# A change to a kernel

A Trainium2 kernel in raw Bass. Each change is traced through the code before it is run; then its result is given, and at the end why.

## The inputs

From the reference program:

~~~python
D_MODEL = 2048
BATCH = 1
SEQ = 256
DEPTH = 2
HEAD_DIM = 128
DN_HEADS = 6
DN_CONV = 4
DN_CHUNK = 64
POOL_WINDOWS = (2, 4, 8, 16)
POOL_GROUPS = 4
POOL_GROUP_DIM = 128
SWA_HEADS = 6
SWA_KV_HEADS = 2
SWA_WINDOW = 128
SWA_BLOCK = 128
ROPE_THETA = 10000.0
D_FF = 5632
FFN_CONV = 3
NORM_EPS = 1e-6
DN_W = DN_HEADS * HEAD_DIM
POOL_W = POOL_GROUPS * POOL_GROUP_DIM
SWA_W = SWA_HEADS * HEAD_DIM
SWA_KV_W = SWA_KV_HEADS * HEAD_DIM
MIX_W = DN_W + POOL_W + SWA_W
IN_SIZES = (3 * DN_W, DN_W, DN_HEADS, DN_HEADS, POOL_W, SWA_W, SWA_KV_W, SWA_KV_W)
IN_W = int(sum(IN_SIZES))
IN_OFFSETS = tuple(int(v) for v in np.cumsum(IN_SIZES)[:-1])
kernel_name = "hybrid_parallel_heads_deltanet_pool_swa"
_drawn_inputs = setup_inputs
def setup_inputs(seed: int = 0) -> dict:
    key = jax.random.key(seed)
    ks = jax.random.split(key, 24)
    f32 = jnp.float32
    def nrm(k, shape, scale):
        return jax.random.normal(k, shape, f32) * scale
    def gain(k, shape):
        return 1.0 + 0.02 * jax.random.normal(k, shape, f32)
    x = jax.random.normal(ks[0], (BATCH, SEQ, D_MODEL), f32)
    offs = jax.random.randint(ks[1], (BATCH, 1), 0, 1024)
    positions = (offs + jnp.arange(SEQ)[None, :]).astype(jnp.int32)
    dt = jnp.exp(jax.random.uniform(ks[2], (DEPTH, DN_HEADS), f32, math.log(1e-3), math.log(1e-1)))
    return {
        "x": x,
        "positions": positions,
        "norm_mix_pre": gain(ks[3], (DEPTH, D_MODEL)),
        "w_in": nrm(ks[4], (DEPTH, D_MODEL, IN_W), D_MODEL ** -0.5),
        "dn_conv_w": nrm(ks[5], (DEPTH, DN_CONV, 3 * DN_W), DN_CONV ** -0.5),
        "dn_a_log": jnp.log(jax.random.uniform(ks[6], (DEPTH, DN_HEADS), f32, 1.0, 16.0)),
        "dn_dt_bias": dt + jnp.log(-jnp.expm1(-dt)),
        "dn_norm_w": gain(ks[7], (DEPTH, HEAD_DIM)),
        "pool_w": nrm(ks[8], (DEPTH, POOL_GROUPS, POOL_GROUP_DIM, POOL_GROUP_DIM), POOL_GROUP_DIM ** -0.5),
        "pool_scale": gain(ks[9], (DEPTH, POOL_W)),
        "swa_sinks": nrm(ks[10], (DEPTH, SWA_HEADS), 1.0),
        "w_out": nrm(ks[11], (DEPTH, MIX_W, D_MODEL), MIX_W ** -0.5),
        "norm_mix_post": gain(ks[12], (DEPTH, D_MODEL)),
        "norm_ffn_pre": gain(ks[13], (DEPTH, D_MODEL)),
        "ffn_w_up": nrm(ks[14], (DEPTH, D_MODEL, 2 * D_FF), D_MODEL ** -0.5),
        "ffn_conv_w": nrm(ks[15], (DEPTH, FFN_CONV, 2 * D_FF), FFN_CONV ** -0.5),
        "ffn_conv_b": nrm(ks[16], (DEPTH, 2 * D_FF), 0.01),
        "ffn_w_down": nrm(ks[17], (DEPTH, D_FF, D_MODEL), D_FF ** -0.5),
        "norm_ffn_post": gain(ks[18], (DEPTH, D_MODEL)),
    }
def setup_inputs(seed=0):
    import zlib
    import numpy as np
    out = dict(_drawn_inputs(seed))
    spreads = {}
    factors = {'dn_norm_w': 3.948, 'pool_scale': 3.342, 'ffn_conv_b': 4.825, 'norm_ffn_post': 3.385}
    for name, (base, spread) in spreads.items():
        noise = np.random.default_rng([zlib.crc32(name.encode()), seed]).standard_normal(out[name].shape)
        drawn = base * np.exp(spread * noise) if base else spread * noise
        out[name] = jnp.asarray(drawn.astype(out[name].dtype))
    for name, factor in factors.items():
        out[name] = (out[name] * factor).astype(out[name].dtype)
    return out
~~~

## The kernel

This version passes the check below. Parts that the changes do not touch are left out, as marked.

~~~python
from contextlib import ExitStack
import concourse.bass as bass
import itertools
import numpy as np
from concourse import mybir
F32 = mybir.dt.float32
F32R = mybir.dt.float32r
I32 = mybir.dt.int32
ALU = mybir.AluOpType
ACT = mybir.ActivationFunctionType
AX = mybir.AxisListType
P = 128
D = 2048
T = 256
TT = T // P
KT = D // P
DEPTH = 2
HD = 128
DN_H = 6
DN_TILES = 3 * DN_H
DN_TAPS = 4
CH = 64
NG = 3
WINDOWS = (2, 4, 8, 16)
NPOOL = 4
# ... lines 26 to 39 left out
NBA = 2 * DN_H
# ... lines 41 to 48 left out
HEAD = [(COL_SK, 40), (COL_SV, 42), (COL_SQ, 0), (COL_SQ + 256, 2), (COL_SQ + 512, 4)]
# ... lines 50 to 65 left out
TURNED = tuple([(a, 0), (b, 0)] + [(bank, n) for bank in rest for n in range(2)]
               for a, b, rest in ((1, 0, (5, 6, 7, 3, 4, 6, 7)), (0, 4, (3, 6, 7, 1, 5, 6, 7))))
# ... lines 68 to 76 stand in the diff
SUMS_SWA = {3: (0, 1), 5: (1, 0), 7: (1, 1)}
SUMS_FULL = {1: (0, 0), 2: (0, 1), 5: (1, 0), 6: (1, 1), 8: (2, 0), 11: (3, 0), 15: (3, 1)}
# ... lines 79 to 81 left out
R_PRE, R_FFN, R_DNC, R_PS = 0, KT, 2 * KT, 2 * KT + DN_TAPS * DN_TILES
R_DNW = R_PS + NPOOL
R_ONE = R_DNW + 1
R_FC = R_ONE
R_FB = R_FC + FFN_TAPS * 2 * FT
# ... lines 87 to 93 stand in the diff
C_INVF = C_COR + NPOOL * 16
C_SGN = C_INVF + 1
C_IDP = C_SGN + 1
C_ALL = C_IDP + CH
def constants():
    c = np.zeros((P, C_ALL), np.float32)
    i, j = np.arange(P)[:, None], np.arange(P)[None, :]
# ... lines 101 to 112 stand in the diff
    c[:, C_SWA + 2 * P:C_SWA + 3 * P] = np.where(j <= i, 0, far)
    for g, w in enumerate(WINDOWS):
# ... lines 115 to 119 left out
def trunk(nc, a, out):
    with ExitStack() as ctx:
        def sb(name, shape, dt=F32):
            return ctx.enter_context(nc.sbuf_tensor(name, shape, dt))
        used = {}
        def sem(name):
            if name not in used:
                used[name] = ctx.enter_context(nc.semaphore(name))
            return used[name]
# ... lines 129 to 140 left out
        scr = sb("scratch", [P, 18, 512])
        const = sb("const", [P, C_ALL])
        cos_t = sb("cos_t", [P, T])
        sin_t = sb("sin_t", [P, T])
        par_all = sb("par", [P, DEPTH, R_ALL])
# ... lines 146 to 153 stand in the diff
        soft = sb("soft", [P, 4, REP, 2])
        mhalf = sb("mhalf", [P, 16])
        inv_rms = sb("inv_rms", [P, T])
        scaled = sb("scaled", [P, 2, 2, T])
        gate_half = scaled[:, 0, 0, :]
        ps = ctx.enter_context(nc.psum_tensor("ps", [P, 8, 512], F32))
        ident = const[:, C_ID:C_ID + P]
# ... lines 161 to 167 stand in the diff
        squares = scr[:, 12:16, :]
        y_ab = scr[:, 16:18, :].rearrange("p a (b n) -> p a b n", b=2)
        half = scr[:, 0:2, :].rearrange("p a (b n) -> p a b n", b=2)
        summed = scr[:, 2:4, :].rearrange("p a (b n) -> p a b n", b=2)
        (q_s, k_s, v_s, z_s, attn, _, _, kbeg, kdec, vb, pw, resid, u_m, e1, e2, vs, gb, eg_row) = (
            scr[:, i, :] for i in range(18))
# ... lines 174 to 186 stand in the diff
            return ps[:, banks[0]:banks[1] + 1, 0:2 * CH]
        def four_times(mask):
            return mask.unsqueeze(1).broadcast_to([P, 4, CH])
        def places(i, c):
            n = (5 - 2 * c) * CH
            flat_scr = scr[:, :, :].rearrange("p a n -> p (a n)")[:, i * 512 + CH * c:i * 512 + CH * c + 2 * n]
# ... lines 193 to 200 stand in the diff
        rows1 = act_t[:, T_DN, :].rearrange("p (l n) -> p l n", l=DEPTH)
        rows2 = act_t[:, T_DN + 1:T_DN + 4, :].rearrange("p a n -> p (a n)").rearrange("p (l b n) -> p l b n", l=DEPTH, b=3)
# ... lines 203 to 205 left out
        def mats(ap):
            return ap.rearrange("p (m n) -> p m n", m=4)
        def over(vec4):
            return vec4.unsqueeze(2).broadcast_to([P, 4, P])
# ... lines 210 to 221 left out
        def at(l):
# ... lines 223 to 246 left out
        def hold(eng, s, value):
            eng.wait_ge(s, value)
            eng.sem_inc(sem("passed"), 1)
# ... lines 250 to 271 left out
        def gates_act(act, l):
            act.wait_ge(sem("gate_x"), l + 1)
            act.activation(gtmp[:, 1], gtmp[:, 0], ACT.Abs).then_inc(sem("gate_abs"), 1)
# ... lines 275 to 278 left out
            act.drain()
            act.activation(gtmp[:, 1], gtmp[:, 1], ACT.Ln, bias=1.0).then_inc(sem("gate_ln"), 1)
# ... lines 281 to 289 stand in the diff
            act.activation(v_tok, ps[:, 2, 0:T], ACT.Copy).then_inc(sem("v_tok_ready"), 1)
            more(0)
# ... lines 292 to 298 left out
            act.activation(soft[:, 2], soft[:, 2], ACT.Exp).then_inc(sem("exps_done"), 1)
# ... lines 300 to 316 left out
        def silu_qkv(act, l, g, ahead=0, parts=(0, 1, 2)):
            bufs = ((0, T_QKV), (1, T_QKV + DN_H), (2, T_QKV + 2 * DN_H))
            hold(act, sem("dn_tapped"), l * 9 + 3 * g + (3 * ahead + parts[-1] + 1))
            for dst, t0 in (bufs[i] for i in parts):
                two = act_t[:, bass.ds(2 * g + (2 * ahead + t0), 2), :].rearrange("p a (t c n) -> p a t c n", t=2, c=2)
                act.activation(places(dst, 0), two[:, :, :, 0, :], ACT.Silu)
                act.activation(places(dst, 1), two[:, :, :, 1, :], ACT.Silu).then_inc(sem("dn_silued"), 1)
        def delta_act(act, l, g, more, begin, ahead, last=False):
            v = l * NG + g + 1
# ... lines 326 to 334 stand in the diff
                           ACT.Silu).then_inc(sem("dn_silued"), 1)
# ... lines 336 to 350 stand in the diff
                act.wait_ge(sem("inv_ready"), 6 * v - 5 + k)
                for c in range(2):
                    act.activation(inv_far[CH * (1 - c):CH * (2 - c)], by_half(inv)[CH * c:CH * (c + 1), 1], ACT.Copy)
                act.wait_ge(sem("residual"), 5 * v - 4 + k)
                act.activation(by_half(resid), two_banks(RESID_BANKS), ACT.Copy).then_inc(sem("resid_copied"), 1)
                if k == 0:
                    begin(0)
# ... lines 358 to 383 stand in the diff
            dve.tensor_tensor(gtmp[:, 0], ba[:, :, DN_H:NBA].rearrange("p t h -> p h t"),
                              heads_all[:, l, 1, :].unsqueeze(2).broadcast_to([P, DN_H, TT]), ALU.add)
            dve.drain().then_inc(sem("gate_x"), 1)
        def gates_dve(dve, l):
# ... lines 388 to 395 left out
            dve.scalar_tensor_tensor(gate[:, 0], gtmp[:, 0], -1.0,
                                     heads_all[:, l, 0, :].unsqueeze(2).broadcast_to([P, DN_H, TT]), ALU.mult, ALU.mult)
# ... lines 398 to 406 stand in the diff
            q3 = act_t[:, T_SQ + 3 * kv:T_SQ + 3 * kv + 3, :]
# ... lines 408 to 416 left out
            dve.tensor_tensor(roped, roped, rope_x, ALU.add).then_inc(sem("roped"), 1)
# ... lines 418 to 461 left out
        def delta_dve(dve, l, g, more, sums, taps, windowed=None):
            v = l * NG + g + 1
            last = windowed is not None
# ... lines 465 to 467 left out
            G, GC, BETA, EG, KD = (gate_g[:, i, :] for i in range(5))
            dve.tensor_copy(mats(gb), over(G)).then_inc(sem("g_spread"), 1)
# ... lines 470 to 480 left out
            dve.tensor_tensor(vec[:, 6, :], vec[:, 6, :], vec[:, 2, :], ALU.mult)
# ... lines 482 to 507 stand in the diff
            dve.drain()
            dve.tensor_tensor(packed(low_m), four_times(ident_p), packed(pw), ALU.subtract)
            dve.wait_ge(sem("n_turned"), v)
            dve.tensor_tensor(packed(inv), packed(ps[:, 5, :]), four_times(ident_p),
                              ALU.add).then_inc(sem("inv_ready"), 1)
            if last:
                sums(0, 1)
# ... lines 515 to 521 stand in the diff
                    taps(0, (k,))
                dve.wait_ge(sem("inv_product"), 5 * v - 4 + k)
                dve.scalar_tensor_tensor(by_half(inv), by_half(inv), 2.0, two_banks(STEP_BANKS), ALU.mult,
                                         ALU.subtract).then_inc(sem("inv_ready"), 1)
                dve.drain()
# ... lines 527 to 593 stand in the diff
            v = l * SWA_KV + kv + 1
# ... lines 595 to 606 left out
            if kv == 0:
                hold(pe, sem("gate_exp"), l + 1)
# ... lines 609 to 616 left out
            for i in range(REP):
                bank, c = 6 + i // 2, (i % 2) * T
                pt = prob_t[:, i, :]
                pe.matmul(ps[:, bank, c:c + P], v_tok[:, 0:P], pt[:, 0:P], start=i != 1, stop=True,
                          skip_group_check=True)
                pe.matmul(ps[:, bank, c + P:c + T], v_tok[:, 0:P], pt[:, P:2 * P], start=False, stop=False,
                          skip_group_check=True)
# ... lines 624 to 627 left out
        def pool_pe(pe, l):
            pe.wait_ge(sem("pooled"), l + 1)
            pe.wait_ge(sem("pool_w_in"), 16 * (l + 1))
            for g in range(NPOOL):
                ins = pe.matmul(ps[:, 3 + 3 * (g // 2), (g % 2) * T:(g % 2 + 1) * T], pool_w[:, g, :],
# ... lines 633 to 643 stand in the diff
                        cols = slice(m * P + CH * c, m * P + CH * (c + 1))
# ... lines 645 to 655 stand in the diff
            def residuals():
# ... lines 657 to 663 left out
            def products():
                for h in range(2):
                    for t in range(2):
                        for c in range(2):
                            m, of = 2 * t + h, rows(c ^ t)
                            right = inv_far[of, CH * h:CH * (h + 1)] if t else chunk(inv, c)[:, m, :]
                            ins = pe.matmul(ps[rows(c), STEP_BANKS[t], CH * h:CH * (h + 1)], packed(resid)[of, m, :],
                                            right, start=h == 0, stop=True, skip_group_check=True)
# ... lines 672 to 687 left out
            if begin:
# ... lines 689 to 698 stand in the diff
                                    start=m == 0, stop=True, skip_group_check=True)
# ... lines 700 to 712 stand in the diff
                more(fill["residual"][k])
                hold(pe, sem("resid_copied"), 5 * v - 4 + k)
# ... lines 715 to 760 stand in the diff
                tail()
            pe.wait_ge(sem("o_ready"), v)
            turn(7, o_m).then_inc(sem("o_turned"), 1)
# ... lines 764 to 781 left out
        def _(sp):
# ... lines 783 to 786 left out
            def first_pair(s):
                dst, src = raw_a[:, 1, 4 * s:4 * s + 4, :], w_in[0, :, 4 * s:4 * s + 4, HEAD[0][0]:HEAD[0][0] + 256]
                if s < 3:
                    sp.dma_start(dst, src).then_inc(sem(f"first_in{s}"), 16)
                else:
                    sp.dma_start(dst, src).then_inc(landed[1], 16)
# ... lines 793 to 795 left out
            def pair(l, q, j, dst, src):
                sp.wait_ge(lo_done, l * SUBS + 8 * j + (4 * q if q < 3 else 4 * q + 4))
                sp.dma_start(dst, src).then_inc(landed[slot(l, q)], 16)
# ... lines 799 to 804 left out
            def post_weights(l, name):
                sp.dma_start(w_post.rearrange("p a n -> p (a n)"),
                             a[name][at(l), :].broadcast_to([P, D])).then_inc(sem("post_w_in"), 16)
            for l in range(DEPTH):
                sp.wait_ge(sem("mixed"), l + 1)
                if l == 0:
                    sp.dma_start(gw[:, 0:KT * NBA].rearrange("p (k n) -> p k n", n=NBA),
                                 w_in[0, :, :, COL_BA:COL_BA + NBA]).then_inc(sem("first_gw"), 16)
                    form_a(l, 2, 0, w_in, HEAD[1][0])
                    sp.dma_start(const[:, C_U:C_ALL], a["consts"][:, C_U:C_ALL]).then_inc(sem("const_in"), 16)
                    form_a(l, 3, 0, w_in, HEAD[2][0])
                    sp.dma_start(scr[:, 0, 0:T].bitcast(I32),
                                 a["positions"].broadcast_to([P, T])).then_inc(sem("pos_in"), 16)
                    for d, v in param_loads(1)[0] + param_loads(0)[1] + param_loads(1)[1]:
                        sp.dma_start(d, v).then_inc(sem("params_in"), 16)
                sp.dma_start(pool_w[:], a["pool_w"][at(l)].rearrange("l g c d -> (l c) g d")).then_inc(sem("pool_w_in"), 16)
                if l > 0:
                    sp.wait_ge(lo_done, (l - 1) * SUBS + 12)
                    sp.dma_start(gw[:, 0:KT * NBA].rearrange("p (k n) -> p k n", n=NBA),
                                 w_in[l, :, :, COL_BA:COL_BA + NBA]).then_inc(sem("gates_in"), 16)
# ... lines 825 to 861 left out
        def _(pool):
            pool.memset(mhalf[:], -0.5).then_inc(sem("mhalf_set"), 1)
            pool.wait_ge(sem("mhalf_set"), 1)
            def root(dst, src, n, of, value, done):
                pool.wait_ge(sem(of), value)
                pool.tensor_tensor(dst, src, mhalf[:, 0:n], ALU.pow).then_inc(sem(done), 1)
# ... lines 868 to 871 left out
            def windows(l):
                hold(pool, sem("evacuated"), l * A_PAIRS + (N_IN + 2))
                hold(pool, sem("uw_done"), NG * l + NG)
# ... lines 875 to 879 left out
                for i in range(1, NPOOL):
                    src, dst = win[i % 2], win[(i + 1) % 2]
# ... lines 882 to 901 left out
        def _(act):
# ... lines 903 to 925 left out
            def pre_norm(l, f, col, blocks=range(8), sums=True):
                later = {1: (0, 0), 2: (0, 1), 3: (0, 2), 4: (0, 3), 5: (1, 0), 6: (1, 1)}
                for b in blocks:
                    for k in (2 * b, 2 * b + 1):
                        if k < 2 or k % 2 == 0:
                            act.wait_ge(sem("h_turned"), turned_count(l, f, k))
                        act.activation(h_hi[:, k, :], turned(f, k), ACT.Copy,
                                       scale=par_all[:, l, col + k:col + k + 1]).then_inc(sem("h_hi_done"), 1)
# ... lines 934 to 938 left out
            def post_norm(l, f, hi_next):
                q_last = P_DOWN + N_DOWN - 1 if f else P_OUT + N_OUT - 1
                def square(t, c):
# ... lines 942 to 947 left out
                    bank = bank_of(f, t, c)
# ... lines 949 to 976 left out
            for l in range(DEPTH):
# ... lines 978 to 1013 left out
                    def more(*places):
                        for n in places:
                            hi_part(l, q + (n + 4) // 4, j, n % 4)
                            if n in halves_at:
                                pair, i = halves_at[n]
                                tile_half(l, q + pair, j, i)
                    return more
                def conv_begin(q, tile, count):
                    act.wait_ge(sem("conv_scaled"), l * 9 + count)
                    for i in range(2):
                        ins = act.activation(act_t[:, bass.ds(tile + (T_QKV + i), 1), :].rearrange("p a n -> p (a n)"),
                                             scaled[:, q % 2, i, :], ACT.Copy,
                                             scale=par_all[:, l, bass.ds(tile + (R_DNC + 3 * DN_TILES + i), 1)])
# ... lines 1027 to 1098 left out
        def _(dve):
# ... lines 1100 to 1190 left out
            def between(l, f):
                def late(t, c):
                    update(l, f, t, c)
# ... lines 1194 to 1256 left out
            for l in range(DEPTH):
# ... lines 1258 to 1260 left out
                def rows(q):
                    return ps[:, q % 2, :].rearrange("p (a n) -> p a n", a=2)
# ... lines 1263 to 1317 left out
                    def more(*places):
                        for n in places:
                            lo_part(l, q + (n + 4) // 4, j, n % 4)
                            if n in sums_at:
                                sums(*sums_at[n])
# ... lines 1323 to 1336 left out
                for kv in range(SWA_KV):
# ... lines 1338 to 1343 left out
                    def taps(i, some=(1, 2, 3)):
                        if 0 <= 2 * kv + i < 3:
                            conv_taps(q + i, 0, DN_H * (2 * kv + i), 2 * kv + i + 1, some)
                    swa_dve(dve, l, kv, more_of(q, 0, SUMS_SWA, sums), sums, taps)
                hold(dve, sem("gate_exp"), l + 1)
                with dve.Fori(0, NG - 1) as g:
# ... lines 1350 to 1355 left out
                    def taps(i, some=(1, 2, 3)):
                        conv_taps(P_GROUP + 4 + i, 2 * g, 2 * g + (DN_H * i + 2), 3 * g + (4 + i), some)
# ... lines 1358 to 1388 left out
                def taps(l, j, ab):
                    dve.wait_ge(sem("half_out"), l * N_UP + 2 * j + (ab + 1))
                    dve.tensor_tensor(summed[:, ab], up_pair(ab, 0), half[:, ab],
                                      ALU.add).then_inc(sem("evacuated"), 1)
                    dve.drain()
                    dve.tensor_tensor(summed[:, ab], summed[:, ab], inv_pair, ALU.mult)
                    dve.drain()
                    for i in range(2):
                        dve.tensor_scalar(y_ab[:, ab, i, :], summed[:, ab, i, :],
                                          par_all[:, l, bass.ds(2 * j + (R_FC + 2 * 2 * FT + ab * FT + i), 1)],
                                          par_all[:, l, bass.ds(2 * j + (R_FB + ab * FT + i), 1)], ALU.mult, ALU.add)
                    for k in range(1, FFN_TAPS):
                        dve.drain()
                        for i in range(2):
                            y = y_ab[:, ab, i, k:T]
                            ins = dve.scalar_tensor_tensor(
                                y, summed[:, ab, i, 0:T - k],
                                par_all[:, l, bass.ds(2 * j + (R_FC + (2 - k) * 2 * FT + ab * FT + i), 1)], y,
                                ALU.mult, ALU.add)
                    if ab == 0:
                        ins.then_inc(sem("gate_tapped"), 1)
# ... lines 1410 to 1434 left out
        def _(pe):
# ... lines 1436 to 1448 left out
            def up_high(q, s, kk, i):
                k, c = 4 * s + kk, 256 * kk + 128 * i
                pe.matmul(ps[:, up_bank(q - P_UP, i), :], w_hi[:, own(q, s), c:c + P],
                          h_both[:, k, :, :].rearrange("p a n -> p (a n)"), start=k == 0, stop=False,
                          skip_group_check=True)
# ... lines 1454 to 1474 left out
            def quarter_a(l, q, j, s, kk):
# ... lines 1476 to 1482 left out
                for n in (2 * kk, 2 * kk + 1):
# ... lines 1484 to 1486 left out
                    ins = pe.matmul(ps[:, i, 0:T], w_lo[:, s, cols], h_hi[:, k, :], start=False, stop=True,
                                    skip_group_check=True)
# ... lines 1489 to 1681 left out
                    def more(count):
                        for n in itertools.islice(left, int(2 * count)):
                            quarter_a(l, q + n // 16, j, n // 4 % 4, n % 4)
# ... lines 1685 to 1692 left out
                    def more(count):
                        for n in itertools.islice(left, int(2 * count)):
                            if n < 32:
                                quarter_a(l, P_POOL + n // 16, 0, n // 4 % 4, n % 4)
                            else:
                                out_quarter(l, (n - 32) // 4, n // 2 % 2, n % 2)
# ... lines 1699 to 1732 left out
~~~

## The check

Each version is built for the chip and then run in the instruction-level simulator with its race detector on. The run must end, and the outputs must be finite and agree with the reference within bounds. A version can fail by a data race, a semaphore race, a deadlock, NaN or inf, wrong values, a read of memory that it has not written, or a refusal by the build. The simulator fills memory that was never written with NaN and refuses most reads of bytes that still belong to an earlier tile.

## Change 1, to the kernel above

~~~diff
--- before.py
+++ after.py
@@ -68,9 +68,9 @@
 ALL_PLACES = {n: n for n in range(16)}
 FILL_SWA = dict(scores=8, turned=4, out=4)
 FILL_FULL = dict(turned=8, normed=2, products=2, n_turned=1, residual=(1, 1, 1, 1, 1), step=(1, 1, 1, 1, 2), uw=2,
-                 states=(0.5, 0.5, 0.5, 0.5), steps=(0.5, 0.5, 0.5), out=2.5, end=0)
+                 added=1.5, state=1, ws=1, out=2.5, end=0)
 FILL_LAST = dict(turned=7, normed=2, products=2, n_turned=1, residual=(1, 1, 1, 1, 1), step=(1, 1, 1, 1, 1), uw=2,
-                 states=(0.5, 0.5, 0.5, 0.5), steps=(0.5, 0.5, 0.5), out=2.5, end=2)
+                 added=1.5, state=1, ws=1, out=2.5, end=2)
 HALVES_SWA = {1: (0, 0), 3: (0, 1), 5: (1, 0), 7: (1, 1)}
 HALVES_FULL = {1: (0, 0), 2: (0, 1), 5: (1, 0), 7: (1, 1), 9: (2, 0), 11: (2, 1), 13: (3, 0), 15: (3, 1)}
 HALVES_LAST = {1: (0, 0), 3: (0, 1), 6: (1, 0), 7: (1, 1)}
@@ -87,7 +87,7 @@
 R_ALL = R_FB + 2 * FT
 FROWS = R_ALL - R_ONE
 C_ID, C_TWO = 0, P
-C_U, C_LS, C_BD = P + NBA, 2 * P + NBA, 3 * P + NBA
+C_U, C_LS, C_ODD = P + NBA, 2 * P + NBA, 3 * P + NBA
 C_SWA = 4 * P + NBA
 C_UP = C_LS + CH
 C_COR = C_SWA + 3 * P
@@ -101,12 +101,12 @@
     same = (i // CH) == (j // CH)
     c[:, C_ID:C_ID + P] = i == j
     c[:, C_TWO:C_U] = (i % NBA == np.arange(NBA)) & (i < N2)
-    c[:, C_U:C_U + P] = same & (i <= j)
+    c[:, C_U:C_U + P] = i <= j
+    c[:, C_ODD:C_ODD + P] = (same & (i <= j)) | (i // CH > j // CH)
     r, n = i % CH, j[:, 0:CH]
     c[:, C_LS:C_LS + CH] = r > n
     c[:, C_UP:C_UP + CH] = r <= n
     c[:, C_IDP:C_IDP + CH] = r == n
-    c[:, C_BD:C_BD + P] = same
     far = np.float32(-1e30)
     c[:, C_SWA:C_SWA + P] = np.where(j <= i, 0, far)
     c[:, C_SWA + P:C_SWA + 2 * P] = np.where(j > i, 0, far)
@@ -146,8 +146,8 @@
         pool_w = sb("pool_w", [P, NPOOL, P])
         heads_all = sb("heads", [P, DEPTH, 3, DN_H])
         small = sb("small", [P, 64])
-        gate = sb("gate", [P, 7, DN_H, TT])
-        gate_g = sb("gate_g", [P, 7, 4])
+        gate = sb("gate", [P, 5, DN_H, TT])
+        gate_g = sb("gate_g", [P, 5, 4])
         gtmp = sb("gtmp", [P, 4, DN_H, TT])
         ba = sb("ba", [P, TT, NBA])
         vec = sb("vec", [P, 11, 4])
@@ -161,7 +161,7 @@
         two_rows = const[:, C_TWO:C_U]
         upper = const[:, C_U:C_U + P]
         lower_p, upper_p, ident_p = (const[:, c0:c0 + CH] for c0 in (C_LS, C_UP, C_IDP))
-        block = const[:, C_BD:C_BD + P]
+        upper_of = (upper, const[:, C_ODD:C_ODD + P])
         inv_pair = inv_rms[:].unsqueeze(1).broadcast_to([P, 2, T])
         h_tok = scr[:, 0:8, :].rearrange("p a (b n) -> p (a b n)", b=1).rearrange("p (t d) -> p t d", t=TT)
         w_post = scr[:, 8:12, :]
@@ -174,13 +174,19 @@
         inv, o_m, low_m = v_s, e1, e1
         inv_far = v_s[:, 4 * CH:6 * CH]
         v_new, state = vs[:, 0:256], vs[:, 256:512]
-        wq = scr[:, 5:7, :].rearrange("p a (m n) -> p (a m) n", m=2).rearrange("p m (c n) -> p m c n", c=4)
-        w_of, qd_of = wq[:, :, 0:4:3, :], wq[:, :, 1:3, :]
+        w_late, q_late = (scr[:, 5, 256 * i:256 * (i + 1)].rearrange("p (h n) -> p h n", h=2) for i in range(2))
+        far_inv, w_early = scr[:, 6, 0:2 * CH].rearrange("p (t n) -> p t n", t=2), scr[:, 6, 2 * CH:4 * CH]
         RESID_BANKS, STEP_BANKS, W_BANKS = (2, 3), (5, 6), (7, 2)
         def packed(ap):
             return ap[:, 0:4 * CH].rearrange("p (m n) -> p m n", m=4)
         def chunk(ap, c):
             return packed(ap)[CH * c:CH * (c + 1)]
+        def far(ap):
+            return ap[:, 4 * CH:8 * CH].rearrange("p (m n) -> p m n", m=4)
+        def late(ap):
+            return ap.rearrange("p (h t n) -> p h t n", h=2, t=2)[:, :, 1, :]
+        def half_rows(b):
+            return slice(CH * b, CH * (b + 1))
         def by_half(ap):
             return ap[:, 0:4 * CH].rearrange("p (t n) -> p t n", t=2)
         def two_banks(banks):
@@ -193,8 +199,6 @@
             return flat_scr.rearrange("p (h b n) -> p h b n", h=2, n=CH)[:, :, 0:3:2, :]
         def halves(ap):
             return ap.rearrange("p (m c n) -> p m c n", m=4, c=2)
-        def state_bank(c):
-            return 2 if c else 6
         rope_x, roped = scr[:, 0:2, :].rearrange("p a (b n) -> p (a b) n", n=T), scr[:, 2:4, :].rearrange("p a (b n) -> p (a b) n", n=T)
         v_tok = scr[:, 5, 0:T]
         prob, prob_t = scr[:, 6:9, 0:3 * P], scr[:, 9:12, 0:3 * P]
@@ -281,9 +285,7 @@
         def decays_act(act, l):
             act.wait_ge(sem("gate_sums"), l + 1)
             act.activation(gate[:, 3], gate[:, 1], ACT.Exp)
-            act.activation(gate[:, 4], gtmp[:, 3], ACT.Exp)
-            act.activation(gate[:, 5:7].rearrange("p v h t -> p (v h t)"), ps[:, 7, 24:48],
-                           ACT.Exp).then_inc(sem("gate_exp"), 1)
+            act.activation(gate[:, 4], gtmp[:, 3], ACT.Exp).then_inc(sem("gate_exp"), 1)
         def swa_act(act, l, kv, more, last, begin):
             v = l * SWA_KV + kv + 1
             act.wait_ge(sem("v_turned"), v)
@@ -326,9 +328,7 @@
             act.wait_ge(sem("kv_turned"), 2 * v - 1)
             act.wait_ge(sem("o_turned"), v)
             act.activation(e2, ps[:, 3, :], ACT.Square).then_inc(sem("k_squared"), 1)
-            for c in range(2):
-                act.activation(halves(e1)[:, :, 1 - c, :], halves(q_s)[:, :, c, :],
-                               ACT.Square).then_inc(sem("q_squared"), 1)
+            act.activation(e1, q_s, ACT.Square).then_inc(sem("q_squared"), 1)
             act.wait_ge(sem("delta_out"), v)
             hold(act, sem("evacuated"), l * A_PAIRS + 4 * g + (P_GROUP + 4 + 2))
             act.activation(z_s, act_t[:, bass.ds(2 * g + T_Z, 2), :].rearrange("p a n -> p (a n)"),
@@ -336,15 +336,16 @@
             act.preload_act_table_set("exp_and_others")
             more(0)
             act.wait_ge(sem("g_spread"), v)
-            for m in range(4):
+            for m in (0, 2):
                 ins = act.activation(mats(kdec)[:, m, :], mats(ps[:, 3, :])[:, m, :], ACT.Copy,
                                      scale=gate_g[:, 4, m:m + 1])
             ins.then_inc(sem("kdec_made"), 1)
             more(1, 2)
             act.wait_ge(sem("decay_arg"), v)
-            act.activation(packed(e1), packed(e1), ACT.Exp, scale=-1.0)
-            act.activation(packed(e2), packed(e2), ACT.Exp).then_inc(sem("decayed"), 1)
-            act.activation(eg_row, ps[:, 2, :], ACT.Exp).then_inc(sem("eg_spread"), 1)
+            act.activation(packed(e2), packed(gb), ACT.Exp).then_inc(sem("decayed"), 1)
+            act.wait_ge(sem("far_arg"), v)
+            act.activation(late(eg_row), late(ps[:, 2, :]), ACT.Exp).then_inc(sem("eg_spread"), 1)
+            act.activation(far(e2), far(gb), ACT.Exp).then_inc(sem("far_decayed"), 1)
             more(3, 4)
             more(5)
             for k in range(5):
@@ -358,26 +359,29 @@
                 more(6 + k)
             begin(1)
             more(11)
-            act.wait_ge(sem("w_done"), v)
-            for c in range(2):
-                ins = act.activation(w_of[:, :, c, :], halves(ps[:, W_BANKS[c], :])[:, :, c, :], ACT.Copy)
-            ins.then_inc(sem("w_copied"), 1)
             act.wait_ge(sem("uw_done"), v)
-            act.activation(u_m, ps[:, 5, :], ACT.Copy).then_inc(sem("u_copied"), 1)
+            for h in range(2):
+                r, n = half_rows(h), slice(256 * h, 256 * (h + 1))
+                ins = act.activation(u_m[r, n], ps[r, 5, n], ACT.Copy)
+            ins.then_inc(sem("u_begun"), 1)
+            act.wait_ge(sem("uw_added"), v)
+            for h in range(2):
+                r, n = half_rows(1 - h), slice(256 * h, 256 * (h + 1))
+                ins = act.activation(u_m[r, n], ps[r, 5, n], ACT.Copy)
+            ins.then_inc(sem("u_copied"), 1)
+            more(12)
+            act.wait_ge(sem("state_done"), v)
+            act.activation(state, ps[:, 3, 0:256], ACT.Copy).then_inc(sem("state_ready"), 1)
             if not last:
                 act.preload_act_table_set("silu_and_others")
             act.wait_ge(sem("attn_ready"), v)
             ahead((0, 1))
             begin(2)
-            more(12, 13)
+            more(13)
             ahead((2,))
             act.wait_ge(sem("o_done"), v)
-            for c in range(2):
-                r = slice(CH * (1 - c), CH * (2 - c))
-                act.activation(e2[r, :], ps[r, state_bank(c), :], ACT.Square).then_inc(sem("o_squared"), 1)
-            for c in range(2):
-                r = slice(CH * (1 - c), CH * (2 - c))
-                act.activation(o_m[r, :], ps[r, state_bank(c), :], ACT.Copy).then_inc(sem("o_copied"), 1)
+            act.activation(e2, ps[:, 2, :], ACT.Square).then_inc(sem("o_squared"), 1)
+            act.activation(o_m, ps[:, 2, :], ACT.Copy).then_inc(sem("o_copied"), 1)
             more(14, 15)
         def gate_x_dve(dve, l):
             dve.drain()
@@ -398,9 +402,11 @@
             dve.drain().then_inc(sem("gate_g_ready"), 1)
         def decays_dve(dve, l):
             dve.wait_ge(sem("gate_summed"), l + 1)
-            dve.tensor_copy(gate[:, 1].rearrange("p h t -> p (h t)"), ps[:, 7, 0:12])
-            dve.drain()
-            dve.tensor_tensor(gtmp[:, 3].rearrange("p h t -> p (h t)"), ps[:, 7, 12:24],
+            for h in range(2):
+                dve.tensor_copy(gate[:, 1, h::2, :],
+                                ps[:, 7, 12 * h:12 * (h + 1)].rearrange("p (h t) -> p h t", t=TT)[:, h::2, :])
+            dve.drain()
+            dve.tensor_tensor(gtmp[:, 3].rearrange("p h t -> p (h t)"), ps[:, 7, 24:36],
                               gate[:, 1].rearrange("p h t -> p (h t)"), ALU.subtract)
             dve.drain().then_inc(sem("gate_sums"), 1)
         def rope_dve(dve, l, kv):
@@ -482,26 +488,30 @@
             dve.scalar_tensor_tensor(vec[:, 10, :], BETA, -1.0, vec[:, 2, :], ALU.mult, ALU.mult)
             dve.drain()
             dve.wait_ge(sem("kdec_made"), v)
-            dve.tensor_tensor(mats(kbeg), mats(ps[:, 3, :]), over(vec[:, 6, :]), ALU.mult)
+            dve.tensor_tensor(late(kbeg), late(ps[:, 3, :]), over(vec[:, 6, :])[:, 1::2, :], ALU.mult)
             dve.wait_ge(sem("kv_turned"), 2 * v)
             dve.tensor_tensor(mats(vb), mats(ps[:, 4, :]), over(vec[:, 7, :]), ALU.mult)
             dve.drain().then_inc(sem("scaled"), 1)
             more(1)
             dve.wait_ge(sem("gc_rows"), v)
+            def since(dst, c, at):
+                rows = half_rows(c)
+                dve.tensor_tensor(dst, halves(ps[:, 2, :])[rows, :, at, :],
+                                  GC[rows].unsqueeze(2).broadcast_to([CH, 4, CH]), ALU.subtract)
             for c in range(2):
-                rows = slice(CH * c, CH * (c + 1))
-                dve.tensor_tensor(chunk(gb, c), halves(ps[:, 2, :])[rows, :, c, :],
-                                  GC[rows].unsqueeze(2).broadcast_to([CH, 4, CH]), ALU.subtract)
-            dve.drain()
-            dve.tensor_scalar(packed(e1), packed(gb), 0.0, None, ALU.max)
-            dve.tensor_scalar(packed(e2), packed(gb), 0.0, None, ALU.min)
-            dve.drain().then_inc(sem("decay_arg"), 1)
+                since(chunk(gb, c), c, c)
+            dve.drain()
+            dve.scalar_tensor_tensor(packed(gb), packed(gb), -1.0, packed(gb), ALU.mult, ALU.min).then_inc(sem("decay_arg"), 1)
             dve.tensor_scalar(vec[:, 4, :], ps[:, 5, 0:4], -2.0 * EPS * HD, EPS * EPS * HD, ALU.mult, ALU.add)
+            for c in range(2):
+                since(far(gb)[half_rows(c)], c, 1 - c)
+            dve.drain()
+            dve.scalar_tensor_tensor(far(gb), far(gb), -1.0, far(gb), ALU.mult, ALU.min).then_inc(sem("far_arg"), 1)
             more(2)
             dve.wait_ge(sem("decayed"), v)
             for m in range(4):
-                em = packed(e1)[:, m, :]
-                dve.scalar_tensor_tensor(em, em, vec[:, 10, m:m + 1], lower_p, ALU.mult, ALU.mult)
+                dve.scalar_tensor_tensor(packed(e1)[:, m, :], packed(e2)[:, m, :], vec[:, 10, m:m + 1], lower_p,
+                                         ALU.mult, ALU.mult)
             dve.drain()
             dve.wait_ge(sem("kk_done"), v)
             dve.tensor_tensor(packed(pw), packed(ps[:, 6, :]), packed(e1), ALU.mult).then_inc(sem("n_ready"), 1)
@@ -515,7 +525,7 @@
             more(3)
             dve.tensor_tensor(packed(e2), packed(e2), four_times(upper_p), ALU.mult)
             dve.wait_ge(sem("eg_spread"), v)
-            dve.tensor_tensor(qd_of, halves(q_s), halves(eg_row), ALU.mult)
+            dve.tensor_tensor(q_late, late(q_s), late(eg_row), ALU.mult)
             for k in range(5):
                 more(4 + k)
                 if 1 <= k < DN_TAPS:
@@ -527,67 +537,71 @@
                 if k == 0:
                     dve.drain()
                     dve.wait_ge(sem("qk_done"), v)
-                    dve.tensor_tensor(packed(attn), packed(ps[:, 7, :]), packed(e2), ALU.mult).then_inc(sem("attn_ready"), 1)
+                    for c in range(2):
+                        dve.tensor_tensor(halves(attn)[half_rows(c), :, c, :], chunk(ps[:, 7, :], c), chunk(e2, c),
+                                          ALU.mult)
+                if k == 1:
+                    dve.wait_ge(sem("far_decayed"), v)
+                    for h in range(2):
+                        r, of = half_rows(h), slice(2 * h, 2 * h + 2)
+                        dve.tensor_tensor(halves(attn)[r, of, 1 - h, :], far(ps[:, 7, :])[r, of, :], far(e2)[r, of, :],
+                                          ALU.mult)
+                        dve.memset(halves(attn)[half_rows(1 - h), of, h, :], 0.0)
+                    for m in range(4):
+                        r = half_rows(1 - m // 2)
+                        ins = dve.scalar_tensor_tensor(far(pw)[r, m, :], far(e2)[r, m, :], vec[r, 10, m:m + 1],
+                                                       far(ps[:, 7, :])[r, m, :], ALU.mult, ALU.mult)
+                    ins.then_inc(sem("attn_ready"), 1)
                 if last and k == 1:
                     sums(1, 1)
             more(9)
             taps(1)
-            dve.memset(state, 0.0)
+            dve.wait_ge(sem("uw_done"), v)
+            dve.tensor_copy(far_inv, ps[:, 6, 0:2 * CH].rearrange("p (t n) -> p t n", t=2))
+            dve.tensor_copy(w_early, ps[:, 3, 0:P]).then_inc(sem("far_ready"), 1)
             more(10)
-            dve.drain().then_inc(sem("state_ready"), 2)
             if not last:
                 sums(2, 1)
+            dve.wait_ge(sem("uw_added"), v)
+            for c in range(2):
+                ins = dve.tensor_copy(w_late[:, :, CH * c:CH * (c + 1)],
+                                      ps[:, W_BANKS[c], 0:2 * CH].rearrange("p (h n) -> p h n", h=2))
+            ins.then_inc(sem("w_copied"), 1)
+            more(11)
             dve.wait_ge(sem("u_copied"), v)
-            for n in range(4):
-                t, c = n // 2, n % 2
-                for h in range(2):
-                    m, b = 2 * h + t, c ^ h
-                    r = slice(CH * b, CH * (b + 1))
-                    dve.wait_ge(sem("ws_done"), 8 * v - 7 + 2 * n + h)
-                    dve.tensor_tensor(v_new[r, h * P:(h + 1) * P], mats(u_m)[r, m, :],
-                                      mats(ps[r, state_bank(b), :])[:, m, :],
-                                      ALU.subtract).then_inc(sem("v_new_ready"), 1)
-                if last and n == 0:
-                    more(11)
-                if not last and n < 3:
-                    taps(2, (1 + n,))
-                if not last and n == 3:
-                    more(11)
-                if n < 3:
-                    for h in range(2):
-                        dve.wait_ge(sem("state_add"), 6 * v - 5 + 2 * n + h)
-                        sh = state[:, h * P:(h + 1) * P]
-                        dve.scalar_tensor_tensor(sh, sh, gate_g[:, 5 + (c ^ h), 2 * h + t:2 * h + t + 1],
-                                                 ps[:, 3 + 4 * h, 0:P], ALU.mult,
-                                                 ALU.add).then_inc(sem("state_ready"), 1)
-                    dve.drain()
+            dve.wait_ge(sem("ws_done"), v)
+            dve.tensor_tensor(v_new.rearrange("p (h n) -> p h n", h=2), late(u_m),
+                              ps[:, 6, 0:256].rearrange("p (h n) -> p h n", h=2),
+                              ALU.subtract).then_inc(sem("v_new_ready"), 1)
             if last:
                 more(12)
                 windowed()
-            dve.wait_ge(sem("o_squared"), 2 * v)
+            else:
+                taps(2)
+            dve.wait_ge(sem("o_squared"), v)
             dve.tensor_reduce(vec[:, 8, :], mats(e2), AX.X, ALU.add)
             dve.drain()
             dve.scalar_tensor_tensor(vec[:, 8, :], vec[:, 8, :], 1.0 / HD, vec[:, 4, :], ALU.mult, ALU.add)
             dve.drain().then_inc(sem("o_ms"), 1)
             more(13 if last else 12)
             dve.wait_ge(sem("o_rs"), v)
-            dve.wait_ge(sem("o_copied"), 2 * v)
+            dve.wait_ge(sem("o_copied"), v)
             dve.tensor_tensor(mats(o_m), mats(o_m), over(vec[:, 9, :]), ALU.mult).then_inc(sem("o_ready"), 1)
             more(*((14, 15) if last else (13, 14, 15)))
             dve.wait_ge(sem("o_turned"), v + 1)
             made = act_t[:, bass.ds(2 * g + T_DN, 2), :].rearrange("p a (t c n) -> p a t c n", t=2, c=2)
             o_of, z_of = (ap.rearrange("p (a t c n) -> p a t c n", a=2, t=2, c=2) for ap in (ps[:, 7, :], z_s))
+            dve.scalar_tensor_tensor(made[:, 0], o_of[:, 0], par_all[:, l, R_DNW:R_DNW + 1], z_of[:, 0],
+                                     ALU.mult, ALU.mult)
             for c in range(2):
-                dve.scalar_tensor_tensor(made[:, 0, :, c, :], o_of[:, 0, :, 1 - c, :], par_all[:, l, R_DNW:R_DNW + 1],
-                                         z_of[:, 0, :, c, :], ALU.mult, ALU.mult)
-            dve.scalar_tensor_tensor(made[:, 1], o_of[:, 1], par_all[:, l, R_DNW:R_DNW + 1], z_of[:, 1],
-                                     ALU.mult, ALU.mult)
+                dve.scalar_tensor_tensor(made[:, 1, :, c, :], o_of[:, 1, :, 1 - c, :], par_all[:, l, R_DNW:R_DNW + 1],
+                                         z_of[:, 1, :, c, :], ALU.mult, ALU.mult)
             dve.drain().then_inc(sem("delta_out"), 1)
         def gates_pe(pe, l):
             pe.wait_ge(sem("gate_g_ready"), l + 1)
             gm = gate[:, 0].rearrange("p h t -> p (h t)")
-            chunk0, chunk1 = (block[:, CH * c:CH * c + 1].broadcast_to([P, P]) for c in range(2))
-            for i, w in enumerate((upper, block, chunk0, chunk1)):
+            every = upper[:, P - 1:P].broadcast_to([P, P])
+            for i, w in enumerate((upper_of[0], upper_of[1], every)):
                 ins = pe.matmul(ps[:, 7, 12 * i:12 * (i + 1)], w, gm, start=True, stop=True)
             ins.then_inc(sem("gate_summed"), 1)
         def swa_pe(pe, l, kv, more):
@@ -633,11 +647,6 @@
                                 win[(g + 1) % 2][:, g, 16:], start=True, stop=True)
             ins.then_inc(sem("pool_mixed"), 1)
         def delta_pe(pe, l, g, more, fill, tail=None, begin=False):
-            def four(bank, w, r):
-                w, r = mats(w), mats(r)
-                for m in range(4):
-                    ins = pe.matmul(ps[:, bank, m * P:(m + 1) * P], w[:, m, :], r[:, m, :], start=True, stop=True)
-                return ins
             def diagonal(bank, w, r):
                 for m in range(4):
                     for c in range(2):
@@ -645,11 +654,42 @@
                         ins = pe.matmul(chunk(ps[:, bank, :], c)[:, m, :], w[:, cols], r[:, cols], start=m == 0,
                                         stop=True, skip_group_check=True)
                 return ins
-            def by_chunk(banks, w, r):
+            def crossed():
                 for m in range(4):
                     for c in range(2):
-                        ins = pe.matmul(halves(ps[:, banks[c], :])[:, m, c, :], mats(w)[CH * c:CH * (c + 1), m, :],
-                                        chunk(r, c)[:, m, :], start=m == 0, stop=True, skip_group_check=True)
+                        right = q_s if c == m // 2 else k_s
+                        ins = pe.matmul(far(ps[:, 7, :])[rows(c), m, :], halves(k_s)[:, m, c, :],
+                                        halves(right)[:, m, 1 - c, :], start=False, stop=True, skip_group_check=True)
+                return ins
+            def late_w(h, c, w, right, start):
+                for d in range(2):
+                    pe.matmul(ps[rows(d), W_BANKS[c], CH * h:CH * (h + 1)], w[:, CH * d:CH * (d + 1)], right,
+                              start=start, stop=True, skip_group_check=True)
+            def u_and_w():
+                for m in range(4):
+                    for c in range(2):
+                        ins = pe.matmul(ps[rows(c), 5, m * P:(m + 1) * P], chunk(inv, c)[:, m, :],
+                                        vb[rows(c), m * P:(m + 1) * P], start=m == 0, stop=True, skip_group_check=True)
+                    h, t = m // 2, m % 2
+                    pe.matmul(ps[rows(h), 6, CH * t:CH * (t + 1)], far(pw)[rows(1 - h), m, :],
+                              chunk(inv, 1 - h)[:, m, :], start=t == 0, stop=True, skip_group_check=True)
+                for h in range(2):
+                    m = 2 * h + 1
+                    for c in range(2):
+                        late_w(h, c, mats(kbeg)[rows(c), m, :], chunk(inv, c)[:, m, :], h == 0)
+                for h in range(2):
+                    m = 2 * h + 1
+                    ins = pe.matmul(ps[rows(h), 3, 0:P], chunk(inv, h)[:, m, :], mats(kbeg)[rows(h), m, :], start=True,
+                                    stop=True, skip_group_check=True)
+                return ins
+            def add_early():
+                for h in range(2):
+                    late_w(h, 1 - h, w_early[rows(h)], far_inv[rows(h), 1, :], False)
+                for t in range(2):
+                    for h in range(2):
+                        m = 2 * h + t
+                        ins = pe.matmul(ps[rows(1 - h), 5, m * P:(m + 1) * P], far_inv[rows(h), t, :],
+                                        mats(u_m)[rows(h), m, :], start=False, stop=True, skip_group_check=True)
                 return ins
             def rows(c):
                 return slice(CH * c, CH * (c + 1))
@@ -689,10 +729,10 @@
                 turn_kv(v)
                 return
             more(fill["turned"])
-            pe.wait_ge(sem("q_squared"), 2 * v)
+            pe.wait_ge(sem("q_squared"), v)
             pe.wait_ge(sem("g_spread"), v)
             for m in range(4):
-                pe.matmul(ps[:, 2, m * P:(m + 1) * P], mats(gb)[:, m, :], upper, start=True, stop=True)
+                pe.matmul(ps[:, 2, m * P:(m + 1) * P], mats(gb)[:, m, :], upper_of[m // 2], start=True, stop=True)
             for m in range(4):
                 for c in range(2):
                     ins = pe.matmul(ps[CH * c:CH * (c + 1), 5, m:m + 1], halves(e1)[:, m, c, :], mhalf[:, 0:1],
@@ -700,13 +740,15 @@
             ins.then_inc(sem("gc_rows"), 1)
             diagonal(6, k_s, k_s).then_inc(sem("kk_done"), 1)
             pe.wait_ge(sem("delta_out"), v)
-            diagonal(7, k_s, q_s).then_inc(sem("qk_done"), 1)
+            diagonal(7, k_s, q_s)
+            crossed().then_inc(sem("qk_done"), 1)
             more(fill["normed"])
             more(fill["products"])
             pe.wait_ge(sem("eg_spread"), v)
             hold(pe, sem("n_ready"), v)
             turn_chunks(5, pw).then_inc(sem("n_turned"), 1)
             more(fill["n_turned"])
+            pe.wait_ge(sem("far_arg"), v)
             for k in range(5):
                 hold(pe, sem("inv_ready"), 6 * v - 5 + k)
                 residuals().then_inc(sem("residual"), 1)
@@ -715,46 +757,39 @@
                 products().then_inc(sem("inv_product"), 1)
                 more(fill["step"][k])
             pe.wait_ge(sem("inv_ready"), 6 * v)
-            pe.wait_ge(sem("attn_ready"), v)
-            by_chunk(W_BANKS, kbeg, inv).then_inc(sem("w_done"), 1)
-            for m in range(4):
-                for c in range(2):
-                    r = slice(CH * c, CH * (c + 1))
-                    ins = pe.matmul(ps[r, 5, m * P:(m + 1) * P], chunk(inv, c)[:, m, :], vb[r, m * P:(m + 1) * P],
-                                    start=m == 0, stop=True, skip_group_check=True)
-            ins.then_inc(sem("uw_done"), 1)
+            hold(pe, sem("attn_ready"), v)
+            u_and_w().then_inc(sem("uw_done"), 1)
             more(fill["uw"])
+            pe.wait_ge(sem("u_begun"), v)
+            hold(pe, sem("far_ready"), v)
+            add_early().then_inc(sem("uw_added"), 1)
+            more(fill["added"])
+            hold(pe, sem("u_copied"), v)
+            for h in range(2):
+                ins = pe.matmul(ps[:, 3, h * P:(h + 1) * P], mats(kdec)[:, 2 * h, :], mats(u_m)[:, 2 * h, :],
+                                start=h == 0, stop=True, skip_group_check=True)
+            ins.then_inc(sem("state_done"), 1)
+            more(fill["state"])
             pe.wait_ge(sem("w_copied"), v)
-            for n in range(4):
-                t, c = n // 2, n % 2
-                def rows_of(h):
-                    return slice(CH * (c ^ h), CH * ((c ^ h) + 1))
-                for h in range(2):
-                    m, b = 2 * h + t, c ^ h
-                    pe.wait_ge(sem("state_ready"), 8 * v - 7 + 2 * n + h)
-                    pe.matmul(ps[:, state_bank(b), m * P:(m + 1) * P],
-                              wq[:, m, 2 * b:2 * b + 2, :].rearrange("p c n -> p (c n)"),
-                              state[:, h * P:(h + 1) * P], start=True, stop=False,
-                              skip_group_check=True).then_inc(sem("ws_done"), 1)
-                more(fill["states"][n])
-                hold(pe, sem("v_new_ready"), 8 * v - 7 + 2 * n + 1)
-                if n < 3:
-                    for h in range(2):
-                        m = 2 * h + t
-                        pe.matmul(ps[:, 3 + 4 * h, 0:P], kdec[rows_of(h), m * P:(m + 1) * P],
-                                  v_new[rows_of(h), h * P:(h + 1) * P],
-                                  start=True, stop=True).then_inc(sem("state_add"), 1)
-                for h in range(2):
-                    m, b = 2 * h + t, c ^ h
-                    ins = pe.matmul(ps[rows_of(1 - h), state_bank(b), m * P:(m + 1) * P], packed(attn)[rows_of(h), m, :],
-                                    v_new[rows_of(h), h * P:(h + 1) * P], start=False, stop=True,
-                                    skip_group_check=True)
-                if n == 3:
-                    ins.then_inc(sem("o_done"), 1)
-                if n < 3:
-                    more(fill["steps"][n])
+            hold(pe, sem("state_ready"), v)
+            for h in range(2):
+                ins = pe.matmul(ps[:, 6, h * P:(h + 1) * P], w_late[:, h, :], state[:, h * P:(h + 1) * P],
+                                start=h == 0, stop=True, skip_group_check=True)
+            ins.then_inc(sem("ws_done"), 1)
+            for h in range(2):
+                pe.matmul(mats(ps[:, 2, :])[:, 2 * h + 1, :], q_late[:, h, :], state[:, h * P:(h + 1) * P],
+                          start=h == 0, stop=False, skip_group_check=True)
+            for h in range(2):
+                pe.matmul(mats(ps[:, 2, :])[:, 2 * h, :], mats(attn)[:, 2 * h, :], mats(u_m)[:, 2 * h, :],
+                          start=False, stop=True, skip_group_check=True)
+            more(fill["ws"])
+            hold(pe, sem("v_new_ready"), v)
+            for h in range(2):
+                ins = pe.matmul(mats(ps[:, 2, :])[:, 2 * h + 1, :], mats(attn)[:, 2 * h + 1, :],
+                                v_new[:, h * P:(h + 1) * P], start=False, stop=True, skip_group_check=True)
+            ins.then_inc(sem("o_done"), 1)
             more(fill["out"])
-            pe.wait_ge(sem("o_copied"), 2 * v)
+            pe.wait_ge(sem("o_copied"), v)
             if tail is None:
                 turn_kv(v + 1)
             else:
~~~

### Trace

1. Hunks in order.
- `FILL_*`: `states/steps` become `added/state/ws`.
- `C_ODD` replaces `C_BD`; `upper` becomes the full 128 triangle.
- `gate`, `gate_g` shrink from 7 rows to 5.
- `upper_of`; `w_late`, `q_late` in slot 5; `far_inv`, `w_early` in slot 6; `far`, `late`, `half_rows`; `state_bank` goes.
- `decays_act`, `decays_dve`, `gates_pe`: bank 7, columns 0:36.
- `delta_act`: unswapped q squares, `kdec` for m 0 and 2, exps from `gb`, two `u_m` copies, state copy, o from bank 2.
- `delta_dve`: `late(kbeg)`, far decays, full `attn`, `far(pw)`, copies from banks 6, 3, 7, 2, one `v_new`.
- `delta_pe`: `crossed`, `u_and_w`, `add_early`, then banks 3, 6, 2.
- Semaphores: `far_arg`, `far_decayed`, `u_begun`, `uw_added`, `far_ready`, `state_done` added; `w_done`, `state_add` removed.

2. Layout. `places` with c=0 has n=320 and gives columns 0, 128, 320, 448; c=1 gives 64, 192, 256, 384. Head h therefore keeps its early chunk in half h. `C_ODD` is `same & i<=j` or `i//CH > j//CH`: half 1 precedes half 0, as the odd head needs. `every` is column 127 of `i <= j`, all ones, so columns 24:36 hold tile totals.

3. Counts. `q_squared`, `o_squared`, `o_copied`, `ws_done`, `v_new_ready`, `state_ready` and the six new semaphores are each incremented once per group; every printed wait on them is for v: 1 first, 4 for l=1 g=0, 6 last. `uw_done` still reaches 3 and 6 for `windows`. The semaphore total grows by four; the full list is left out.

4. Is anything read unwritten? `kdec` written and read at m 0, 2. `kbeg` written by `late`, read at `m = 2*h+1`. `eg_row` late on both sides. `attn`: diagonal halves at k=0; at k=1 rows h × half 1-h, and the memset on rows 1-h × half h, which completes all four blocks. `far(pw)[rows(1 - m//2), m]` is written and read as `rows(1-h)`. `u_m`: `add_early` reads `rows(h)` of head h, which is the `u_begun` copy. Bank 6 columns 0:128 and bank 3 columns 0:128 are written on both row halves. The copy `gate` → `gate_g` is left out.

5. Written-bits. The Trainium skill, "PSUM — Partial Sum Buffer", says a first matmul clears the bits of the bank on the quadrants it writes, and a later one overwrites where the bit is clear.
- Bank 7: `diagonal` starts at m=0 for both c; `crossed` overwrites columns 256:512.
- Banks 7/2 in `late_w`: h=0 starts on both d, h=1 overwrites columns 64:128, `add_early` adds onto set bits.
- Bank 5: start at m=0 per half; `add_early` adds.
- Bank 2 output: columns 128:256 start, 384:512, 0:128, 256:384 overwrite, then the `v_new` matmuls add on m 1, 3.
The banks of `out_quarter` are left out.

6. Bank conflicts.
- Bank 2 early: DVE `since` reads, `drain`, `far_arg`; ACT waits `far_arg`; PE waits `eg_spread` before `residuals`.
- `u_and_w` writes 5, 6 after `inv_ready` 6v, 7 after `attn_ready`, 2 and 3 after the last `resid_copied` hold.
- After `uw_done`: ACT reads 5, DVE reads 6 and 3. `add_early` waits `u_begun`.
- After `uw_added`: ACT reads 5, DVE reads 7 and 2; PE writes 3 behind `far_ready`.
- PE rewrites 2 behind `w_copied`; DVE reads 6 while PE's output matmuls write only 2.
- Row tiles: the same page forbids two row tiles in one bank × quadrant at once. In `u_and_w` each bank × quadrant has one row tile. `add_early` uses the other tile on banks 5, 7, 2, but `far_ready` lies behind `uw_done`, which fires on the last matmul, and matmuls complete in program order.

7. Increments on the last of several instructions. `far_ready` sits on the `w_early` copy, directly behind the `far_inv` copy; `w_copied`, `u_begun`, `u_copied` are alike. The Trainium skill, "VectorE: DVE Perf Modes", says the next op does not start until the pipe empties, except that one which is not held starts earlier, and warns that this is no visibility fence for a same-engine read-after-write. The reader here is another engine behind a semaphore, and the paired writes are disjoint. A small doubt remains. `attn_ready` is also covered by the drains before `inv_ready` 6v.

8. Same-engine neighbours and reuse. `drain` precedes both in-place `-|x|` instructions on `gb`; `packed` and `far` columns are disjoint. `packed(e2)` is masked in place after drained reads and read at k=0 after a drain. ACT writes `e2` behind `decay_arg` and `far_arg`. DVE writes `packed(e1)` after `gc_rows`, which ends PE's read of the squares. `ahead((0, 1))` overwrites q, k behind `attn_ready`; `ahead((2,))` overwrites `inv` behind `uw_done`. The final Square into `e2` follows `o_done`. Next group's `gb` copy follows DVE's `far_decayed` wait; `u_m` and `state` follow ACT's `o_done` wait. Two-SBUF-input instructions use the same row range `r`.

9. Deadlock through the fills? Cumulative PE quarters, FULL: 48 before `u_and_w`, 52, 55, 57, 59, 64. LAST: 44, 48, 51, 53, 55, 60, 64. The middle section gives 3+2+2 = 7, equal to the old 4+3. New chain: ACT `more(12)` precedes `state_ready`. PE then holds at 57 or 53 quarters, past place 12 (52 in FULL, fewer in LAST). DVE reaches `more(11)` needing only `uw_added`, so a weight load gated on `lo_done` is not held by `state_ready`. `sums(2, 1)` comes after `far_ready` and needs no `add_early`. `begin(2)` follows `state_ready`, `taps(2)` follows `v_new_ready`. The waits inside `hi_part` and `lo_part` are left out; the printed lines form no cycle.

10. Values. `pw` = -A, `low_m` = I+A, `inv` is the transposed inverse. The late chunk needs u2 = L2⁻¹vb2 + L2⁻¹·pw21·u1. `crossed` with c≠h gives late k rows × early k columns; scaled by `vec[r, 10]` and `far(e2)` it is pw21. The bank-6 matmul contracts late rows with `chunk(inv, 1-h)` and yields (L2⁻¹pw21)ᵀ on rows h, the lhsT that `add_early` uses. The W correction goes to `W_BANKS[1-h]`, columns of head h, and `w_late[:, h, half c]` matches. With c=h, `crossed` gives early keys × late queries, stored at `attn[rows h, half 1-h]`. State = kdecᵀu for t=0, `v_new` = u − W·state, o = q_late·state + attnᵀ·v_new. Output rows are now unswapped, matching `vec[:, 4]` from unswapped squares, and `made` unswaps head 1 only. The exponent arguments of the decays are all at most zero, so none of them overflows.

11. Weighing. No printed line gives a race, a cycle, an unwritten read or a wrong block. The riskiest new access is `add_early` writing bank 5 and reading `far_inv`, `w_early`, `u_m`; it is closed by `pe.wait_ge(sem("u_begun"), v)` and `hold(pe, sem("far_ready"), v)`. What remains is step 7's doubt and the left-out fill waits. The version should pass.

Verdict before the run: it passes the check (chance of passing: 80 in 100).

### Result

The version passed the check. It also gave the right result on a Trainium2 chip.

## Why change 1 passed

A near version failed with a data race:

~~~text
PsumBankConflict: PSUM bank conflict (core 0): Activation READ(ps) and the earlier DVE READ(ps) both use PSUM bank 2, partitions 0-31, and nothing orders them: the earlier instruction is DVE instruction #203 and engine Activation is only synchronized with DVE instructions through #201.
Prior Instruction I-2992 : DVE TensorTensor out=[dt.float32@scratch_set+8448:[[9216, 64], [1, 256]]] in=[dt.float32@ps_set+1088:[[4096, 64], [128, 4], [1, 64]], dt.float32@gate_g_set+4:[[20, 64], [1, 4], [0, 64]]] op=AluOpType.subtract 
[cut]
~~~

From that version to this one:

~~~diff
--- before.py
+++ after.py
@@ -344,6 +344,6 @@
             act.wait_ge(sem("decay_arg"), v)
             act.activation(packed(e2), packed(gb), ACT.Exp).then_inc(sem("decayed"), 1)
+            act.wait_ge(sem("far_arg"), v)
             act.activation(late(eg_row), late(ps[:, 2, :]), ACT.Exp).then_inc(sem("eg_spread"), 1)
-            act.wait_ge(sem("far_arg"), v)
             act.activation(far(e2), far(gb), ACT.Exp).then_inc(sem("far_decayed"), 1)
             more(3, 4)
~~~

The tightest place is PSUM bank 2 in the decay section. The change adds a second pair of VectorE reads, `since(far(gb)[half_rows(c)], c, 1 - c)`, issued after the instruction that increments `decay_arg`, while ScalarE reads the same bank for `eg_row`. The Trainium skill, "PSUM — Partial Sum Buffer", states the rule: two engines on one bank × quadrant collide, read against read and on disjoint columns included, with an error status and wrong data. The message applies the same rule.

In the near version the `eg_row` Exp stood above `act.wait_ge(sem("far_arg"), v)`, ordered only by `decay_arg`. The message fits: ScalarE is synchronized through #201, and I-2992, #203, subtracts a broadcast `gate_g` column from 64 partitions at `ps_set+1088` = 2·512 + 64, bank 2, half 1. That is the far `since` with c=0; between it and the `decay_arg` instruction lies one instruction, the `vec[:, 4, :]` scaling. The ScalarE read is likely the `eg_row` Exp, the moved line.

With the wait first, `far_arg` fires on the `ALU.min` instruction behind both far reads and `dve.drain()`. Before the change `decay_arg` sufficed, as it followed every VectorE read of bank 2 there. The near version on a chip: not run.

The trace in hindsight. Step 6 decided it: its first item names `since`, the drain, `far_arg` and ScalarE's wait, the very ordering the near version lacked, although step 11 ranked `add_early` riskier. Step 3 is right in "The semaphore total grows by four": `decayed` and `eg_spread` stay, six are added, and `w_done` and `state_add` go, so the sum 6 − 2 = 4 stands. Steps 3, 4, 5 and 9 rested on left-out lines: the semaphore list, the `gate_g` copy, `out_quarter`'s banks, the fill waits. The result settles those and step 7's doubt for the check; the chip run gave right values.

To carry over. When a change adds VectorE reads of a PSUM bank after an existing semaphore increment, check that ScalarE's read of that bank waits on a semaphore raised behind the new reads, or that the new reads are ordered behind ScalarE's, since two readers on one bank × quadrant collide when nothing orders them.
